# A change to a kernel

A Trainium2 kernel in Tile. Each change is traced through the code before it is run; then its result is given, and at the end why.

## The inputs

From the reference program:

~~~python
D_MODEL = 2048
BATCH = 1
SEQ = 256
DEPTH = 2
HEAD_DIM = 128
ROPE_THETA = 500000.0
ROPE_DIM = HEAD_DIM // 4
N_MEM = 256
X_HEADS = 4
MOBA_HEADS = 8
MOBA_BLOCK = 256
MOBA_TOPK = 3
MOBA_QCHUNK = 32
NSA_HEADS = 8
NSA_GROUPS = 2
NSA_CMP_LEN = 32
NSA_CMP_STRIDE = 16
NSA_SEL_LEN = 64
NSA_TOPK = 16
NSA_WINDOW = 512
NSA_QCHUNK = 64
WIN_QBLOCK = 128
RET_HEADS = 8
RET_DK = 256
RET_DV = 512
RET_CHUNK = 128
RET_THETA = 10000.0
D_FF = 5632
CONV_WIDTH = 3
N_EVEN = (DEPTH + 1) // 2
N_ODD = DEPTH // 2
RMS_EPS = 1e-6
NEG = -1e30
FORCE = 1e9
AB_SIZES = (MOBA_HEADS * HEAD_DIM,) * 3 + (NSA_HEADS * HEAD_DIM,) + (NSA_GROUPS * HEAD_DIM,) * 6 + (NSA_HEADS * 3,)
AB_COLS = sum(AB_SIZES)
C_SIZES = (RET_HEADS * RET_DK,) * 2 + (RET_HEADS * RET_DV,) * 2
C_COLS = sum(C_SIZES)
kernel_name = 'hybrid_moba_nsa_retention_convffn'
~~~

The reference program's inputs, by name, type and shape:

~~~text
x: float32 [1, 256, 2048]
mem: float32 [1, 256, 2048]
positions: int32 [1, 256]
norm_mix: float32 [2, 2048]
norm_cross: float32 [2, 2048]
norm_ffn: float32 [2, 2048]
norm_mem: float32 [2048]
norm_final: float32 [2048]
w_in_ab: float32 [1, 2048, 5656]
cmp_pe_k: float32 [1, 32, 128]
cmp_w1_k: float32 [1, 4096, 128]
cmp_w2_k: float32 [1, 128, 128]
cmp_pe_v: float32 [1, 32, 128]
cmp_w1_v: float32 [1, 4096, 128]
cmp_w2_v: float32 [1, 128, 128]
w_out_ab: float32 [1, 2048, 2048]
w_in_c: float32 [1, 2048, 12288]
ret_gn: float32 [1, 8, 512]
w_out_c: float32 [1, 4096, 2048]
w_q_x: float32 [2, 2048, 512]
w_kv_x: float32 [2, 2048, 1024]
w_o_x: float32 [2, 512, 2048]
w_up: float32 [2, 2048, 11264]
conv_w: float32 [2, 3, 11264]
conv_b: float32 [2, 11264]
w_down: float32 [2, 5632, 2048]
~~~

## The kernel

This version passes the check below.

~~~python
from contextlib import ExitStack
from collections import deque
from itertools import chain
import numpy as np
import concourse.bass as bass
import concourse.tile as tile
from concourse import mybir
from concourse._compat import with_exitstack
from concourse.masks import make_identity
F32 = mybir.dt.float32
F32R = mybir.dt.float32r
BF16 = mybir.dt.bfloat16
I32 = mybir.dt.int32
AF = mybir.ActivationFunctionType
ALU = mybir.AluOpType
AX = mybir.AxisListType
P = 128
S = 256
D = 2048
ND = D // P
EPS = 1e-6
NEG = -1e30
D_FF = 5632
NFF = D_FF // P
RET_HEADS = 8
FFN_CHUNKS = (6, 6, 8, 8, 8, 8)
MAGIC = 12582912.0
PAR, PAR_END = {}, 0
for _name, _n in (("mix", 32), ("cross", 32), ("mem", 16), ("ffn", 32), ("gn", 32), ("pe_k", 32),
                  ("pe_v", 32), ("conv0", 352), ("conv1", 352)):
    PAR[_name] = (PAR_END, PAR_END + _n)
    PAR_END += _n
def cols(c0, c1, n):
    return [(c, n) for c in range(c0, c1, n)]
WIDTHS = {
    "w_in_ab": cols(0, 2048, 256) + cols(2048, 3072, 512) + cols(3072, 5376, 256) + [(5376, 280)],
    "w_in_c": cols(0, 4096, 256) + cols(4096, 8192, 512) + cols(8192, 12288, 256),
    "w_up": cols(0, 2 * D_FF, 256),
    "w_q_x": cols(0, 512, 256),
    "w_kv_x": cols(0, 512, 256) + [(512, 512)],
    "w_out_ab": cols(0, D, 512),
    "w_out_c": cols(0, D, 512),
    "w_o_x": cols(0, D, 512),
    "w_down": cols(0, D, 512),
}
PI_IN = 3.1415925
def pieces(value, n, bits, top):
    out, rest, q = [], float(value), float(top)
    for _ in range(n):
        p = np.floor(rest / q) * q
        out.append(float(p))
        rest -= p
        q /= 2.0**bits
    out.append(float(np.float32(rest)))
    return out
@with_exitstack
def hybrid_kernel(ctx: ExitStack, tc: tile.TileContext, a, out):
    nc = tc.nc
    pe, act, dve, pool = nc.tensor, nc.scalar, nc.vector, nc.gpsimd
    sb = ctx.enter_context(tc.tile_pool(name="sb", bufs=1))
    ps = ctx.enter_context(tc.tile_pool(name="ps", bufs=1, space=bass.MemoryType.PSUM))
    count = [0]
    def new(shape, dt=F32, tag=None, bufs=1):
        count[0] += 1
        name = f"t{count[0]}"
        return sb.tile(shape, dt, name=name, tag=tag or name, bufs=bufs)
    def work(shape=(P, S), tag="w", bufs=12):
        return new(list(shape), F32, tag, bufs)
    def long():
        return new([P, 512], F32, "long", 9)
    def small(n):
        return new([P, n], F32, "small", 12)
    def acc_tile():
        count[0] += 1
        return ps.tile([P, 2, 512], F32, name=f"acc{count[0]}", tag="acc", bufs=2)
    def bank():
        count[0] += 1
        return ps.tile([P, 512], F32, name=f"bank{count[0]}", tag="bank", bufs=4)
    def slab_tile():
        return new([P, 2 * S], F32R, "xs", 32)
    ident = new([P, P])
    make_identity(nc, ident)
    ones = new([P, P])
    pool.memset(ones, 1.0)
    eps = new([P, 1])
    pool.memset(eps, EPS)
    ident_bf = new([P, P], BF16)
    def raw_tile():
        return new([P, 1024], F32, "raw", 4)
    par = new([P, PAR_END])
    def load_par(eng, *names):
        c0, c1 = PAR[names[0]][0], PAR[names[-1]][1]
        eng.dma_start(par[:, c0:c1], a["par"][:, c0:c1])
    def gain(name):
        return par[:, PAR[name][0] : PAR[name][1]]
    conv = [gain(f"conv{l}").rearrange("p (i j) -> p i j", i=4) for l in range(2)]
    def slabs4(name, i, dst, eng):
        eng.dma_start(dst, a[name][:, i * 4 * S : (i + 1) * 4 * S].rearrange("p (s t) -> p s t", t=S))
    class Norm:
        def __init__(self):
            self.sq = new([P, 8], F32, "sq", 2)
        def add(self, t, g):
            junk = new([P, 512], F32, "p", 7)
            act.activation(junk, part(t, g), AF.Square, accum_out=self.sq[:, 4 * t + g : 4 * t + g + 1])
        def column(self):
            v = small(2)
            dve.tensor_reduce(v, self.sq.rearrange("p (t i) -> p t i", t=2), axis=AX.X, op=ALU.add)
            self.c = rsqrt_of(v, D)
            return self.c
        def row_steps(self):
            self.r = new([P, S], F32, "rstd", 2)
            self.column()
            yield
            yield
            act.activation(self.r, on_rows(self.c), AF.Copy)
    def rsqrt_col(sums, n):
        b = bank()
        for t in range(2):
            pe.matmul(b[:, t : t + 1], sums[:, t * P : (t + 1) * P], ones[:, 0:1], start=True, stop=True)
        return rsqrt_of(b[:, 0:2], n)
    def rsqrt_of(sums, n, r=None):
        v = small(2)
        dve.tensor_scalar(v, sums, 1.0 / n, EPS, op0=ALU.mult, op1=ALU.add)
        i = new([P, 2], I32, "smalli", 4)
        dve.tensor_scalar(i, v.bitcast(I32), 1, None, op0=ALU.logical_shift_right)
        r = r.bitcast(I32) if r is not None else new([P, 2], I32, "rcol", 4)
        dve.tensor_scalar(r, i, -1.0, 1597463007.0, op0=ALU.mult, op1=ALU.add)
        r = r.bitcast(F32)
        dve.tensor_scalar_mul(v, v, -0.5)
        for _ in range(3):
            q = small(2)
            dve.tensor_mul(q, r, r)
            dve.tensor_mul(q, q, v)
            dve.scalar_tensor_tensor(r, q, 1.5, r, op0=ALU.add, op1=ALU.mult)
        return r
    def on_rows(col):
        b = bank()
        for t in range(2):
            pe.matmul(b[:, t * P : (t + 1) * P], col[:, t : t + 1].to_broadcast([P, P]), ident, start=True, stop=True)
        return b[:, 0:S]
    def xhat_hi(x, h, gcol):
        act.activation(x[:, 0:S], h, AF.Copy, scale=gcol)
    def xhat_lo(x, h, gcol):
        dve.scalar_tensor_tensor(x[:, S:], h, gcol, x[:, 0:S].bitcast(F32), op0=ALU.mult, op1=ALU.subtract)
    def xhat(h, gcol):
        x = slab_tile()
        xhat_hi(x, h, gcol)
        xhat_lo(x, h, gcol)
        return x
    def split(src):
        x = slab_tile()
        act.activation(x[:, 0:S], src, AF.Copy)
        dve.tensor_sub(x[:, S:], src, x[:, 0:S].bitcast(F32))
        return x
    class Weight:
        def __init__(self, name, k, layer=0):
            self.flat, self.k = a[name][layer], k
        def part(self, s, m, c0, ncol):
            o = self.k * c0 + s * P * ncol
            return self.flat[o : o + P * m * ncol].rearrange("(p f) -> p f", p=P)
    def weights(w, s0, ns, c0, ncol):
        per = 1024 // ncol
        for r0 in range(0, ns, per):
            m = min(per, ns - r0)
            raw, hi, lo = raw_tile(), new([P, 1024], F32R, "whi", 4), new([P, 1024], F32R, "wlo", 4)
            nc.sync.dma_start(raw[:, 0 : m * ncol], w.part(s0 + r0, m, c0, ncol))
            act.activation(hi[:, 0 : m * ncol], raw[:, 0 : m * ncol], AF.Copy)
            dve.tensor_sub(lo[:, 0 : m * ncol], raw[:, 0 : m * ncol], hi[:, 0 : m * ncol].bitcast(F32))
            for i in range(m):
                yield hi[:, i * ncol : (i + 1) * ncol], lo[:, i * ncol : (i + 1) * ncol]
    def product_b(w, xs, c0, evac, s0=0, n=2):
        run(product_b_steps(weights(w, s0, len(xs), c0, 2 * P), xs, evac), n=n)
    side = deque()
    def pump(n=2):
        for g in [side[i] for i in range(min(n, len(side)))]:
            if next(g, run) is run:
                side.remove(g)
    def run(*gens, n=2):
        gens = list(gens)
        while gens:
            for g in list(gens):
                if next(g, run) is run:
                    gens.remove(g)
                pump(n)
    def product_b_steps(ws, xs, evac, step=4, n=None, turn=True):
        acc = acc_tile()
        n = n or len(xs)
        for i, k0 in enumerate(range(0, n, step)):
            ks = range(k0, min(k0 + step, n))
            parts = [next(ws) for _ in ks]
            last = ks[-1] == n - 1
            kj = [(k, j) for k in ks for j in range(2)]
            jk = [(k, j) for j in range(2) for k in ks]
            def upper(order, end):
                for k, j in order:
                    pe.matmul(acc[:, j, :], parts[k - k0][0][:, j * P : (j + 1) * P], xs[k], start=(k == 0),
                              stop=(end and k == n - 1))
            def lower(order, end):
                for k, j in order:
                    pe.matmul(acc[:, j, 0:S], parts[k - k0][1][:, j * P : (j + 1) * P], xs[k][:, 0:S], start=False,
                              stop=(end and k == n - 1))
            if turn and i % 2:
                lower(kj, False)
                upper(jk if last else kj, last)
            else:
                upper(kj, False)
                lower(jk if last else kj, last)
            if not last:
                yield
        for j in range(2):
            evac(j, acc[:, j, :])
    def product_a(w, xs, c0, ncol, evac, n=2):
        run(product_a_steps(w, xs, c0, ncol, evac), n=n)
    def product_a_steps(w, xs, c0, ncol, evac, s0=0, ws=None, n=None):
        n = n or len(xs)
        ws = ws or weights(w, s0, n, c0, ncol)
        acc = acc_tile()
        for k in range(n):
            hi, lo = next(ws)
            for t in range(2):
                o = acc[:, t, 0:ncol]
                xh = xs[k][:, t * P : (t + 1) * P]
                xl = xs[k][:, S + t * P : S + (t + 1) * P]
                pe.matmul(o, xh, hi, start=(k == 0), stop=False)
                pe.matmul(o, xh, lo, start=False, stop=False)
                pe.matmul(o, xl, hi, start=False, stop=(k == n - 1))
            if (k + 1) % max(1, 1024 // ncol) == 0 and k < n - 1:
                yield
        for t in range(2):
            evac(t, acc[:, t, 0:ncol])
    def halves(acc):
        t = work()
        act.activation(t, acc[:, S:], AF.Copy)
        u = work()
        dve.tensor_add(u, acc[:, 0:S], t)
        return u
    def into(dst, acc, row):
        dve.tensor_mul(dst, halves(acc), row)
    res = [new([P, D]) for _ in range(2)]
    def part(t, g):
        return res[t][:, 512 * g : 512 * g + 512]
    def feed(norm, xs, gains):
        def turn(g):
            yield
            yield
            for s in range(4 * g, 4 * g + 4):
                b = bank()
                for t in range(2):
                    pe.transpose(b[:, t * P : (t + 1) * P], res[t][:, s * P : (s + 1) * P], ident)
                xs[s] = xhat(b[:, 0:S], gains[:, s : s + 1])
        def f(g):
            for t in range(2):
                norm.add(t, g)
            side.append(turn(g))
        return f
    w_ab = Weight("w_in_ab", D)
    xs_mix = []
    x_in = [long().rearrange("p (s t) -> p s t", t=S) for _ in range(ND // 2)]
    held = [[], []]
    ready = [deque(), deque()]
    first = [product_b_steps(iter(ready[i].popleft, None), xs_mix, lambda j, acc, i=i: held[i].append(halves(acc)), n=ND, turn=False)
             for i in range(2)]
    sums = None
    def load_x(h):
        nc.sync.dma_start(x_in[h].rearrange("p s t -> p (s t)"), a["x"][:, 2 * h * S : (2 * h + 2) * S])
    act.activation(new([P, 1]), eps, AF.Copy, scale=eps)
    engines = {mybir.EngineType.Activation, mybir.EngineType.DVE, mybir.EngineType.PE}
    with tc.manual_schedule(engines=engines):
        load_par(nc.sync, "mix")
        first_raw = raw_tile()
        for h in range(2):
            load_x(h)
            nc.sync.dma_start(first_raw[:, 512 * h : 512 * h + 512], w_ab.part(0, 4, 4096, 256)[:, 512 * h : 512 * h + 512])
        for i in range(5):
            if i < 4:
                raws = [first_raw if i == 0 else raw_tile(), raw_tile()]
                his = [new([P, 1024], F32R, "whi", 4) for _ in range(2)]
                los = [new([P, 1024], F32R, "wlo", 4) for _ in range(2)]
                for q in range(2):
                    if i or q:
                        nc.sync.dma_start(raws[q], w_ab.part(4 * i, 4, 4096 + 256 * q, 256))
                for h in {0: (2, 3), 1: (4, 5, 6, 7)}.get(i, ()):
                    load_x(h)
                for k in range(4):
                    s = 4 * i + k
                    xs_mix.append(slab_tile())
                    g = gain("mix")[:, s : s + 1]
                    xhat_hi(xs_mix[s], x_in[s // 2][:, s % 2, :], g)
                    c = slice(k * 256, k * 256 + 256)
                    if i == 0:
                        dve.tensor_copy(his[0][:, c], raws[0][:, c])
                    xhat_lo(xs_mix[s], x_in[s // 2][:, s % 2, :], g)
                for q in range(2):
                    if i or q:
                        act.activation(his[q], raws[q], AF.Copy)
                    dve.tensor_sub(los[q], raws[q], his[q].bitcast(F32))
                    ready[q].extend((his[q][:, c : c + 256], los[q][:, c : c + 256]) for c in range(0, 1024, 256))
            if i > 0:
                for g in first:
                    next(g, None)
            if i < 4:
                for h in range(2):
                    x2 = x_in[2 * i + h].rearrange("p s t -> p (s t)")
                    if sums is None:
                        sums = long()
                        act.activation(sums, x2, AF.Square)
                    else:
                        sq = long()
                        act.activation(sq, x2, AF.Square)
                        dve.tensor_add(sums, sums, sq)
    col = new([P, 2])
    row = new([P, S], F32, "rstd", 2)
    kcv = [long().rearrange("p (g n) -> p g n", g=2) for _ in range(2)]
    tri = new([P, P], BF16)
    cmask = new([P, 2, 16])
    def setup_steps():
        load_par(pool, "cross", "pe_v")
        tri_f = work((P, P))
        pool.dma_start(tri_f, a["c_tri"])
        dve.tensor_copy(tri, tri_f)
        dve.tensor_copy(ident_bf, ident)
        pool.dma_start(cmask, a["c_cmask"])
        yield
        load_par(pool, "conv0", "conv1")
        for t in range(2):
            nc.sync.dma_start(res[t], a["rows"][t * P : (t + 1) * P, :])
    sin_l, cos_l = {}, {}
    def angle_steps(l):
        posi = new([P, S], I32, "w", 12)
        pool.dma_start(posi, a["positions"][0].partition_broadcast(P))
        yield
        yield
        x, y, k = work(), work(), work()
        dve.tensor_copy(k, posi)
        dve.tensor_scalar_mul(x, k, cst[:, 1 - l : 2 - l])
        for period, parts in ((two_pi * 4096, pieces(two_pi * 4096, 6, 7, 256.0)),
                              (two_pi, pieces(two_pi, 4, 7, 2.0**-4))):
            dve.tensor_scalar(k, x, 1.0 / period, MAGIC, op0=ALU.mult, op1=ALU.add)
            dve.tensor_scalar(k, k, MAGIC, None, op0=ALU.subtract)
            for i, c in enumerate(parts):
                dve.scalar_tensor_tensor(x, k, -c, x, op0=ALU.mult, op1=ALU.add)
                if i % 3 == 2:
                    yield
        dve.tensor_scalar(y, x, np.pi / 2, -two_pi, op0=ALU.is_gt, op1=ALU.mult)
        dve.scalar_tensor_tensor(y, x, np.pi / 2, y, op0=ALU.add, op1=ALU.add)
        for src, dst in ((x, sin_l), (y, cos_l)):
            dve.tensor_scalar(src, src, PI_IN, -PI_IN, op0=ALU.min, op1=ALU.max)
            dst[l] = new([P, S]) if l else new([P, S], F32, "k", 12)
            act.activation(dst[l], src, AF.Sin)
    two_pi = 2.0 * np.pi
    cst = new([P, 4])
    pool.dma_start(cst, a["c_cols"])
    def softmax(s, spans, scale=1.0, gate=None):
        p = new([P, 512], F32, "p", 7)
        nm, sm, r = small(2), small(2), small(2)
        for t, (c0, c1) in enumerate(spans):
            dve.tensor_reduce(nm[:, t : t + 1], s[:, c0:c1], axis=AX.X, op=ALU.max, negate=True)
        if scale != 1.0:
            dve.tensor_scalar_mul(nm, nm, scale)
        for t, (c0, c1) in enumerate(spans):
            act.activation(p[:, c0:c1], s[:, c0:c1], AF.Exp, bias=nm[:, t : t + 1], scale=scale,
                           accum_out=sm[:, t : t + 1])
        dve.reciprocal(r, sm)
        if gate is not None:
            dve.tensor_mul(r, r, gate)
        for t, (c0, c1) in enumerate(spans):
            dve.tensor_scalar_mul(p[:, c0:c1], p[:, c0:c1], r[:, t : t + 1])
        return p
    def transposed(p, blocks, width):
        b = bank()
        for i, (t, kb) in enumerate(blocks):
            c = t * width + kb * P
            pe.transpose(b[:, i * P : (i + 1) * P], p[:, c : c + P], ident)
        n = len(blocks) * P
        pt = new([P, 512], F32, "p", 7)
        act.activation(pt[:, 0:n], b[:, 0:n], AF.Copy)
        return pt
    CAUSAL = ((0, P), (P, 3 * P))
    def causal(q, k, gate=None):
        s = bank()
        pe.matmul(s[:, 0:P], q[:, 0:P], k[:, 0:P], start=True, stop=False)
        pe.matmul(s[:, 0:P], ident_bf, tri, start=False, stop=True)
        pe.matmul(s[:, P : 3 * P], q[:, P:], k, start=True, stop=False)
        pe.matmul(s[:, 2 * P : 3 * P], ident_bf, tri, start=False, stop=True)
        return softmax(s, CAUSAL, 1.0, gate)
    def causal_t(p):
        return transposed(p, [(0, 0), (0, 1), (0, 2)], 0)
    def pv(o, v, pt, c0, first=True, last=True):
        pe.matmul(o[:, 0:S], v[0][:, c0 : c0 + P], pt[:, 0:S], start=first, stop=False)
        pe.matmul(o[:, P:S], v[1][:, c0 : c0 + P], pt[:, S : 3 * P], start=False, stop=last)
    mem_rms = []
    def mem_part(i):
        m = raw_tile()
        nc.sync.dma_start(m, a["mem"][:, 4 * i * S : (4 * i + 4) * S])
        return m
    def mem_rms_steps():
        total = new([P, S])
        for i in range(4):
            m = mem_part(i)
            act.activation(m, m, AF.Square)
            dve.tensor_add(m[:, 0:512], m[:, 0:512], m[:, 512:])
            if i == 0:
                dve.tensor_add(total, m[:, 0:S], m[:, S : 2 * S])
            else:
                dve.tensor_add(m[:, 0:S], m[:, 0:S], m[:, S : 2 * S])
                dve.tensor_add(total, total, m[:, 0:S])
            yield
            yield
        c = new([P, 2])
        b = bank()
        for t in range(2):
            pe.matmul(b[:, t : t + 1], total[:, t * P : (t + 1) * P], ones[:, 0:1], start=True, stop=True)
        rsqrt_of(b[:, 0:2], D, c)
        yield
        yield
        act.activation(total, on_rows(c), AF.Copy)
        mem_rms.extend((total, c))
    def cross(l, xs, norm, head_done):
        scale = P**-0.5
        qt, kt = [], []
        def ev_q(j, acc):
            q = new([P, S], F32, "k", 12)
            into(q, acc, norm.r)
            qt.append(q)
        xm = []
        w_q, w_kv, w_o = Weight("w_q_x", D, l), Weight("w_kv_x", D, l), Weight("w_o_x", 512, l)
        def mem_steps():
            for i in range(4):
                m = mem_part(i)
                for s in range(4):
                    xm.append(xhat(m[:, s * S : (s + 1) * S], gain("mem")[:, 4 * i + s : 4 * i + s + 1]))
                yield
        side.extend((norm.row_steps(), mem_steps()))
        run(*[product_b_steps(weights(w_q, 0, ND, 2 * P * blk, 2 * P), xs, ev_q) for blk in range(2)], n=4)
        def ev_k(j, acc):
            k = new([P, S], F32, "k", 12)
            into(k, acc, mem_rms[0])
            kt.append(k)
        os, vs = [None] * 4, []
        def head(h):
            yield
            s = bank()
            for t in range(2):
                pe.matmul(s[:, t * S : (t + 1) * S], qt[h][:, t * P : (t + 1) * P], kt[h], start=True, stop=True)
            p = softmax(s, ((0, S), (S, 2 * S)), scale)
            yield
            yield
            yield
            pt = transposed(p, [(t, kb) for kb in range(2) for t in range(2)], S)
            while not vs:
                yield
            o = bank()
            for kb in range(2):
                pe.matmul(o[:, 0:S], vs[kb][:, h * P : (h + 1) * P], pt[:, kb * S : (kb + 1) * S], start=(kb == 0), stop=(kb == 1))
            os[h] = split(o[:, 0:S])
        for blk in range(2):
            product_b(w_kv, xm, blk * 2 * P, ev_k, n=4)
            side.extend(head(2 * blk + i) for i in range(2))
        v = [long(), long()]
        product_a(w_kv, xm, 512, 512, lambda t, acc: act.activation(v[t], acc, AF.Copy, scale=mem_rms[1][:, t : t + 1]),
                  n=4)
        vs.extend(v)
        while side:
            pump(4)
        out_product(w_o, os, 0, head_done)
    def residual(g, done=None):
        def ev(t, acc):
            dve.tensor_add(part(t, g), part(t, g), acc)
            if t and done is not None:
                done(g)
        return ev
    def out_product(w, xs, s0, done=None):
        for g in range(4):
            run(product_a_steps(w, xs, 512 * g, 512, residual(g, done), s0=s0))
    def mixer_ab(xs, row, col, kcv):
        w = w_ab
        scale = P**-0.5
        cos_k, cos_q, row_q = new([P, S], F32, "tabs", 3), new([P, S], F32, "tabs", 3), new([P, S], F32, "tabs", 3)
        sin_k = new([32, S])
        def start_steps():
            b = bank()
            for t in range(2):
                for h in range(2):
                    c = h * S + t * P
                    pe.matmul(b[:, t : t + 1], sums[:, c : c + P], ones[:, 0:1], start=(h == 0), stop=(h == 1))
            rsqrt_of(b[:, 0:2], D, col)
            yield
            yield
            act.activation(row, on_rows(col), AF.Copy)
            for i in range(2):
                for j in range(2):
                    dve.tensor_mul(kcv[i][:, j, :], held[i][j], row)
            yield from angle_steps(0)
            dve.tensor_copy(cos_k, row)
            dve.tensor_mul(cos_k[0:32, :], row[0:32, :], cos_l[0][0:32, :])
            dve.tensor_scalar_mul(cos_q, cos_k, scale)
            dve.tensor_scalar_mul(row_q, row, scale)
            dve.scalar_tensor_tensor(sin_k, sin_l[0][0:32, :], cst[0:32, 2:3], row[0:32, :], op0=ALU.mult, op1=ALU.mult)
        swap = [(i + 16) % 32 for i in range(32)]
        def rotated(dst, u, isq):
            m = work()
            dve.stream_shuffle(m[0:32, :], u[0:32, :], swap)
            dve.tensor_mul(dst, u, cos_q if isq else cos_k)
            dve.scalar_tensor_tensor(m[0:32, :], m[0:32, :], scale if isq else 1.0, sin_k, op0=ALU.mult, op1=ALU.mult)
            dve.tensor_add(dst[0:32, :], dst[0:32, :], m[0:32, :])
        def block(c0, ev):
            product_b(w, xs, c0, ev)
        def compress(i, kind, t, done):
            w1 = a["cmp_w1_" + kind][0].rearrange("(l d) j -> d l j", d=P)
            rs = []
            for f in range(8):
                r = new([P, 512], F32, "xs", 32).rearrange("p (l j) -> p l j", j=P)
                nc.sync.dma_start(r, w1[:, 4 * f : 4 * f + 4, :])
                rs.append(r)
            for _ in range(4):
                yield
            v = t.rearrange("p g (n l) -> p l g n", l=16)
            es = []
            for f in range(2):
                pe_t = gain("pe_" + kind)[:, 16 * f : 16 * f + 16]
                e = long()[:, 0:480].rearrange("p (l g n) -> p l g n", l=16, g=2)
                for g in range(2):
                    dve.tensor_add(e[:, :, g, :], v[:, :, g, f : f + 15], pe_t.unsqueeze(2).to_broadcast([P, 16, 15]))
                es.append(e)
            hp = bank()
            w2 = new([P, P], F32, "cmp_w2", 1)
            nc.sync.dma_start(w2, a["cmp_w2_" + kind][0])
            for f in range(4):
                yield
                for li in range(8):
                    ll = 8 * f + li
                    pe.matmul(hp[:, 0:30], rs[ll // 4][:, ll % 4, :], es[f // 2][:, ll % 16].rearrange("p g n -> p (g n)"),
                              start=(ll == 0), stop=(ll == 31))
            ex = small(32)
            act.activation(ex[:, 0:30], hp[:, 0:30], AF.Exp, scale=-1.0)
            dve.tensor_scalar_add(ex[:, 0:30], ex[:, 0:30], 1.0)
            dve.reciprocal(ex[:, 0:30], ex[:, 0:30])
            if kind == "k":
                hs = small(32)
                dve.tensor_mul(hs[:, 0:30], hp[:, 0:30], ex[:, 0:30])
                yield
                yield
                b = bank()
                pe.matmul(b[:, 0:30], w2, hs[:, 0:30], start=True, stop=True)
                kc = new([P, 2, 15])
                dve.tensor_copy(kc.rearrange("p g n -> p (g n)"), b[:, 0:30])
                done.append(kc)
            else:
                hss = []
                for g in range(2):
                    hs = new([P, 4, 32], F32, "cmp_hs", 2)
                    pool.memset(hs, 0.0)
                    for r in range(4):
                        dve.tensor_mul(hs[:, r, 0:15], hp[:, 15 * g : 15 * g + 15], ex[:, 15 * g : 15 * g + 15])
                    hss.append(hs)
                yield
                yield
                vcs = []
                for g in range(2):
                    b = bank()
                    pe.matmul(b[:, 0:P], hss[g].rearrange("p r n -> p (r n)"), w2, start=True, stop=True)
                    vc = new([P, P])
                    dve.tensor_copy(vc, b[:, 0:P])
                    vcs.append(vc)
                done.append(vcs)
        vs = long().rearrange("p (t c) -> p t c", t=2)
        vw = long().rearrange("p (t c) -> p t c", t=2)
        ks = [long().rearrange("p (g n) -> p g n", g=2) for _ in range(2)]
        gate = new([P, 2, 24])
        def ev_w(t, acc):
            act.activation(vw[:, t, :], acc[:, 0:256], AF.Copy, scale=col[:, t : t + 1])
            dve.tensor_scalar(gate[:, t, :], acc[:, 256:280], col[:, t : t + 1], -1.0, op0=ALU.mult, op1=ALU.mult)
        comp = []
        side.extend((start_steps(), setup_steps()))
        side.append(compress(0, "k", kcv[0], comp))
        product_a(w, xs, 4864, 256, lambda t, acc: act.activation(vs[:, t, :], acc, AF.Copy, scale=col[:, t : t + 1]))
        product_a(w, xs, 5376, 280, ev_w)
        act.activation(gate, gate, AF.Exp)
        dve.tensor_scalar_add(gate, gate, 1.0)
        dve.reciprocal(gate, gate)
        side.append(compress(1, "v", kcv[1], comp))
        block(4608, lambda j, acc: rotated(ks[0][:, j, :], halves(acc), False))
        block(5120, lambda j, acc: rotated(ks[1][:, j, :], halves(acc), False))
        gate_v = gate.rearrange("p t (h c) -> p t h c", c=3)
        def nsa_queries(g, blk, qr, qu):
            def ev(j, acc):
                u = halves(acc)
                q0 = new([P, S], F32, "k", 12)
                dve.tensor_mul(q0, u, row_q)
                q1 = new([P, S], F32, "k", 12)
                rotated(q1, u, True)
                qu.append(q0)
                qr.append(q1)
            block(3072 + (2 * g + blk) * 2 * P, ev)
        def nsa_group(g, qr, qu):
            yield
            yield
            while not comp:
                yield
            sc = bank()
            scv = sc[:, 0:128].rearrange("p (t r n) -> p t r n", t=2, r=4)
            for t in range(2):
                for r in range(4):
                    pe.matmul(scv[:, t, r, 0:15], qu[r][:, t * P : (t + 1) * P], comp[0][:, g, :], start=True, stop=True)
            e = work((P, 2, 4, 16))
            pcp = work((P, 2, 4, 32))
            pool.memset(pcp, 0.0)
            for t in range(2):
                dve.tensor_add(e[:, t, :, 0:15], scv[:, t, :, 0:15],
                               cmask[:, t, 0:15].unsqueeze(1).to_broadcast([P, 4, 15]))
            mx = small(8)
            mxv = mx.rearrange("p (t r) -> p t r", t=2)
            dve.tensor_reduce(mxv, e[:, :, :, 0:15], axis=AX.X, op=ALU.max)
            dve.tensor_scalar_max(mx, mx, -1e29)
            for t in range(2):
                dve.tensor_sub(e[:, t, :, 0:15], e[:, t, :, 0:15],
                               mxv[:, t, :].unsqueeze(2).to_broadcast([P, 4, 15]))
            act.activation(e[:, :, :, 0:15], e[:, :, :, 0:15], AF.Exp)
            sm = small(8)
            smv = sm.rearrange("p (t r) -> p t r", t=2)
            dve.tensor_reduce(smv, e[:, :, :, 0:15], axis=AX.X, op=ALU.add)
            dve.tensor_scalar_max(sm, sm, 1e-30)
            dve.reciprocal(sm, sm)
            dve.tensor_mul(smv, smv, gate_v[:, :, 4 * g : 4 * g + 4, 0])
            for t in range(2):
                dve.tensor_mul(pcp[:, t, :, 0:15], e[:, t, :, 0:15],
                               smv[:, t, :].unsqueeze(2).to_broadcast([P, 4, 15]))
            side.extend(nsa_head(g, r, qr[r]) for r in range(4))
            yield
            yield
            yield
            b = bank()
            for t in range(2):
                pe.transpose(b[:, t * P : (t + 1) * P], pcp[:, t].rearrange("p r n -> p (r n)"), ident)
            pct = work()
            dve.tensor_copy(pct, b[:, 0:S])
            pcts[g] = pct
        def nsa_head(g, r, q):
            h = 4 * g + r
            p_s = causal(q, ks[0][:, g, :], gate_v[:, :, h, 1])
            p_w = causal(q, ks[1][:, g, :], gate_v[:, :, h, 2])
            yield
            yield
            t_s = causal_t(p_s)
            yield
            t_w = causal_t(p_w)
            yield
            while len(comp) < 2:
                yield
            vc = comp[1]
            o = bank()
            pe.matmul(o[:, 0:S], vc[g][32 * r : 32 * r + 32, :], pcts[g][32 * r : 32 * r + 32, :], start=True, stop=False)
            pv(o, (vs[:, 0], vs[:, 1]), t_s, g * P, first=False, last=False)
            pv(o, (vw[:, 0], vw[:, 1]), t_w, g * P, first=False)
            os[8 + h] = split(o[:, 0:S])
        def moba_head(i, q, k, v):
            yield
            yield
            p = causal(q, k)
            yield
            yield
            t = causal_t(p)
            yield
            o = bank()
            pv(o, v, t, (i % 4) * P)
            os[i] = split(o[:, 0:S])
        os, pcts = [None] * 16, {}
        for g in range(2):
            qr, qu = [], []
            for blk in range(2):
                nsa_queries(g, blk, qr, qu)
            side.append(nsa_group(g, qr, qu))
        for quad in range(2):
            v = [long(), long()]
            product_a(w, xs, 2048 + quad * 512, 512,
                      lambda t, acc: act.activation(v[t], acc, AF.Copy, scale=col[:, t : t + 1]))
            for pair in range(2):
                i0 = 4 * quad + 2 * pair
                qs, kk = [], []
                def evq(j, acc):
                    q = new([P, S], F32, "k", 12)
                    rotated(q, halves(acc), True)
                    qs.append(q)
                def evk(j, acc):
                    k = new([P, S], F32, "k", 12)
                    rotated(k, halves(acc), False)
                    kk.append(k)
                block(i0 * P, evq)
                block(1024 + i0 * P, evk)
                side.extend(moba_head(i0 + j, qs[j], kk[j], v) for j in range(2))
        order = list(range(8, 16)) + list(range(0, 8))
        return order, os
    def ffn(l, xs, norm, done):
        side.append(norm.row_steps())
        cp = conv[l]
        w_up, w_down = Weight("w_up", D, l), Weight("w_down", D_FF, l)
        def convolved(acc, j):
            t = work()
            act.activation(t, acc[:, S:], AF.Copy)
            u = long()[:, 0 : S + 2]
            pool.memset(u[:, 0:2], 0.0)
            dve.tensor_add(t, acc[:, 0:S], t)
            dve.tensor_mul(u[:, 2:], t, norm.r)
            c = work()
            act.activation(c, u[:, 2:], AF.Identity, bias=cp[:, 3, j : j + 1], scale=cp[:, 2, j : j + 1])
            dve.scalar_tensor_tensor(c, u[:, 1 : S + 1], cp[:, 1, j : j + 1], c, op0=ALU.mult, op1=ALU.add)
            dve.scalar_tensor_tensor(c, u[:, 0:S], cp[:, 0, j : j + 1], c, op0=ALU.mult, op1=ALU.add)
            return c
        def up(s0, n):
            os = []
            for pair in range(n // 2):
                j0 = s0 + 2 * pair
                gs = []
                def ev_gate(j, acc):
                    c = convolved(acc, j0 + j)
                    sg = new([P, S], F32, "k", 12)
                    act.activation(sg, c, AF.Silu)
                    gs.append(sg)
                def ev_val(j, acc):
                    c = convolved(acc, NFF + j0 + j)
                    dve.tensor_mul(c, c, gs[j])
                    os.append(split(c))
                product_b(w_up, xs, j0 * P, ev_gate, n=4)
                product_b(w_up, xs, (NFF + j0) * P, ev_val)
            return os
        s0, prev = 0, None
        for n in FFN_CHUNKS:
            os = up(s0, n)
            if prev is not None:
                out_product(w_down, prev[1], prev[0])
            prev = (s0, os)
            s0 += n
        out_product(w_down, prev[1], prev[0], done)
    def mixer_c(xs, norm, done):
        w = Weight("w_in_c", D)
        w_out = Weight("w_out_c", 2 * D)
        cos_r, sin_r = new([P, S], F32, "tabs", 3), new([P, S], F32, "tabs", 3)
        def start_steps():
            yield from norm.row_steps()
            dve.tensor_mul(cos_r, cos_l[1], norm.r)
            dve.tensor_mul(sin_r, sin_l[1], norm.r)
        side.append(start_steps())
        def rot_block(c0):
            us = []
            product_b(w, xs, c0, lambda j, acc: us.append(halves(acc)))
            r = long().rearrange("p (d n) -> p d n", d=2)
            m = work()
            dve.tensor_mul(r[:, 0, :], us[0], cos_r)
            dve.tensor_mul(m, us[1], sin_r)
            dve.tensor_sub(r[:, 0, :], r[:, 0, :], m)
            m = work()
            dve.tensor_mul(r[:, 1, :], us[0], sin_r)
            dve.tensor_mul(m, us[1], cos_r)
            dve.tensor_add(r[:, 1, :], r[:, 1, :], m)
            return r
        def head(h):
            dec = new([P, S], F32, "k", 12)
            pool.dma_start(dec, a["c_decay"][h])
            q = rot_block(h * 2 * P)
            k = rot_block(D + h * 2 * P)
            v = [long(), long()]
            def ev_v(t, acc):
                sm = small(1)
                act.activation(v[t], acc, AF.Identity, scale=norm.c[:, t : t + 1], accum_out=sm)
                dve.tensor_scalar_mul(sm, sm, -1.0 / 512)
                dve.tensor_scalar_add(v[t], v[t], sm)
            product_a(w, xs, 2 * D + h * 512, 512, ev_v)
            sgs = []
            y = [long(), long()]
            def ev_g(j, acc):
                u = work()
                into(u, acc, norm.r)
                g = new([P, S], F32, "k", 12)
                act.activation(g, u, AF.Silu)
                sgs.append(g)
            def attend():
                sp = bank()
                for d in range(2):
                    pe.matmul(sp[:, 0:S], k[:, d, 0:P], q[:, d, :], start=(d == 0), stop=(d == 1))
                for d in range(2):
                    pe.matmul(sp[:, S : S + P], k[:, d, P:], q[:, d, P:], start=(d == 0), stop=(d == 1))
                pr = new([P, 512], F32, "p", 7)
                dve.tensor_mul(pr[:, 0:S], sp[:, 0:S], dec)
                dve.tensor_mul(pr[:, S : S + P], sp[:, S : S + P], dec[:, 0:P])
                yield
                ssq = None
                for half in range(2):
                    b = bank()
                    for i in range(2):
                        c0 = (2 * half + i) * P
                        o = b[:, i * S : (i + 1) * S]
                        pe.matmul(o, v[0][:, c0 : c0 + P], pr[:, 0:S], start=True, stop=False)
                        pe.matmul(o[:, P:], v[1][:, c0 : c0 + P], pr[:, S : S + P], start=False, stop=True)
                    act.activation(y[half], b, AF.Copy)
                    sq = new([P, 512], F32, "p", 7)
                    act.activation(sq, b, AF.Square)
                    part = work()
                    dve.tensor_add(part, sq[:, 0:S], sq[:, S:])
                    if half:
                        dve.tensor_add(ssq, ssq, part)
                    else:
                        ssq = part
                yield
                yield
                c = rsqrt_col(ssq, 512)
                yield
                yield
                yield
                rs = work()
                act.activation(rs, on_rows(c), AF.Copy)
                for s in range(4):
                    ys = y[s // 2][:, s % 2 * S : (s % 2 + 1) * S]
                    dve.scalar_tensor_tensor(ys, ys, gain("gn")[:, 4 * h + s : 4 * h + s + 1], rs, op0=ALU.mult, op1=ALU.mult)
            side.append(attend())
            for blk in range(2):
                product_b(w, xs, 2 * D + 4096 + h * 512 + blk * 2 * P, ev_g)
            assert not side
            os = []
            for s in range(4):
                z = work()
                dve.tensor_mul(z, y[s // 2][:, s % 2 * S : (s % 2 + 1) * S], sgs[s])
                os.append(split(z))
            return os
        prev = None
        for hp in range(RET_HEADS // 2):
            os = head(2 * hp) + head(2 * hp + 1)
            if prev is not None:
                out_product(w_out, prev[1], prev[0])
            prev = (8 * hp, os)
        out_product(w_out, prev[1], prev[0], done)
    class Ordered:
        def __init__(self, order, os):
            self.order, self.os = order, os
        def __getitem__(self, k):
            return self.os[self.order[k]]
    def stage(gains):
        norm, xs = Norm(), [None] * ND
        return norm, xs, feed(norm, xs, gains)
    def mix_out(g, os, done):
        w = Weight("w_out_ab", D)
        ws = chain(weights(w, 8, 8, g * 512, 512), weights(w, 0, 8, g * 512, 512))
        return product_a_steps(None, os, 0, 512, residual(g, done), ws=ws, n=ND)
    def layers():
        os = Ordered(*mixer_ab(xs_mix, row, col, kcv))
        norm, xs, done = stage(gain("cross"))
        run(mix_out(0, os, done), mix_out(1, os, done))
        assert not any(x is None for x in os.os)
        side.extend((angle_steps(1), mem_rms_steps()))
        for g in range(2, 4):
            run(mix_out(g, os, done), n=4)
        n_ffn, xs_f, done = stage(gain("ffn"))
        cross(0, xs, norm, done)
        n_mix, xs_m, done = stage(gain("mix")[:, ND:])
        ffn(0, xs_f, n_ffn, done)
        norm, xs, done = stage(gain("cross")[:, ND:])
        mixer_c(xs_m, n_mix, done)
        n_ffn, xs_f, done = stage(gain("ffn")[:, ND:])
        cross(1, xs, norm, done)
        norm = Norm()
        gains = [long() for _ in range(4)]
        for g in range(4):
            pool.dma_start(gains[g], a["norm_final"][g * 512 : (g + 1) * 512].partition_broadcast(P))
        ys = {}
        def final(g):
            for t in range(2):
                norm.add(t, g)
                ys[t, g] = new([P, 512], F32, "xs", 32)
                dve.tensor_mul(ys[t, g], part(t, g), gains[g])
        ffn(1, xs_f, n_ffn, final)
        c = norm.column()
        for g in range(4):
            for t in range(2):
                y = ys[t, g]
                if t == 0:
                    dve.tensor_scalar_mul(y, y, c[:, t : t + 1])
                else:
                    act.activation(y, y, AF.Copy, scale=c[:, t : t + 1])
                (nc.sync if t == 0 else act).dma_start(out[0, t * P : (t + 1) * P, g * 512 : (g + 1) * 512], y)
    with tc.manual_schedule(engines={mybir.EngineType.PE}):
        layers()
def constants():
    q, k = np.arange(P)[:, None], np.arange(P)[None, :]
    tri = np.where(k <= q, 0.0, NEG).astype(np.float32)
    tok = np.arange(2)[None, :, None] * P + np.arange(P)[:, None, None]
    cmask = np.where(np.arange(16)[None, None, :] * 16 + 31 <= tok, 0.0, NEG).astype(np.float32)
    def inv(theta, half):
        e = -np.arange(half, dtype=np.float32) / np.float32(half)
        return np.power(np.float64(np.float32(theta)), e.astype(np.float64)).astype(np.float32)
    cols = np.zeros((P, 4), np.float32)
    cols[:, 0] = inv(10000.0, 128)
    cols[:, 1] = inv(500000.0, 16)[np.arange(P) % 16]
    cols[:, 2] = np.where(np.arange(P) % 32 < 16, -1.0, 1.0)
    g = 1.0 - 2.0 ** (-5.0 - np.arange(RET_HEADS))
    n, m = np.arange(2 * P)[None, None, :], np.arange(P)[None, :, None]
    decay = np.where(n >= m, g[:, None, None] ** np.maximum(n - m, 0), 0.0) / 16.0
    return {"c_tri": tri, "c_cmask": cmask, "c_cols": cols, "c_decay": decay.astype(np.float32)}
def columns(v):
    return np.ascontiguousarray(v.reshape(-1, P).T)
def features(v):
    return np.ascontiguousarray(v[0].T.reshape(ND, P, S).transpose(1, 0, 2).reshape(P, ND * S))
def laid_out(name, w):
    groups = FFN_CHUNKS if name == "w_down" else (w.shape[1] // P,)
    out = []
    for c0, n in WIDTHS[name]:
        s0 = 0
        for g in groups:
            for r0 in range(0, g, 1024 // n):
                m = min(1024 // n, g - r0)
                r = (s0 + r0) * P
                part = w[:, r : r + m * P, c0 : c0 + n].reshape(-1, m, P, n).transpose(0, 2, 1, 3)
                out.append(part.reshape(-1, m * P * n))
            s0 += g
    return np.concatenate(out, axis=1)
def arranged(inputs):
    data = {k: np.ascontiguousarray(inputs[k]) for k in ("positions", "cmp_w1_k", "cmp_w2_k", "cmp_w1_v", "cmp_w2_v")}
    data["x"], data["mem"] = features(inputs["x"]), features(inputs["mem"])
    data["rows"], data["norm_final"] = np.ascontiguousarray(inputs["x"][0]), np.ascontiguousarray(inputs["norm_final"])
    par = {"mix": inputs["norm_mix"], "cross": inputs["norm_cross"], "mem": inputs["norm_mem"], "ffn": inputs["norm_ffn"],
           "gn": inputs["ret_gn"], "pe_k": inputs["cmp_pe_k"], "pe_v": inputs["cmp_pe_v"]}
    for l in range(2):
        par[f"conv{l}"] = np.concatenate([inputs["conv_w"][l], inputs["conv_b"][l][None]])
    data["par"] = np.concatenate([columns(par[k]) for k in PAR], axis=1)
    for name in WIDTHS:
        data[name] = laid_out(name, inputs[name])
    return data
def kernel(**inputs):
    import concourse.bacc as _bacc
    from concourse.bass_utils import run_bass_kernel_spmd as _run
    nc = _bacc.Bacc("TRN2", target_bir_lowering=False, num_devices=1)
    arrays, args = {}, {}
    data = arranged({k: np.asarray(v) for k, v in inputs.items()})
    data.update(constants())
    for name, v in data.items():
        arrays[f"in_{name}_dram"] = v
        args[name] = nc.dram_tensor(f"in_{name}_dram", v.shape, mybir.dt.from_np(v.dtype), kind="ExternalInput").ap()
    out = nc.dram_tensor("out_0_dram", (1, S, D), F32, kind="ExternalOutput").ap()
    with tile.TileContext(nc) as tc:
        hybrid_kernel(tc, args, out)
    r = _run(nc, [arrays], core_ids=[0])
    return r.results[0]["out_0_dram"]
~~~

## The check

Each version is built for the chip and then run in the instruction-level simulator with its race detector on. The run must end, and the outputs must be finite and agree with the reference within bounds. A version can fail by a data race, a semaphore race, a deadlock, NaN or inf, wrong values, a read of memory that it has not written, or a refusal by the build. The simulator fills memory that was never written with NaN and refuses most reads of bytes that still belong to an earlier tile. Tile gives a tile its slot at its first write; tiles of one tag take their slots in the order in which the code first writes them, while other ready work may be reordered; a deadlock over slots is found when the kernel is built. The race detector takes semaphore waits and drains, with what follows from them, as order. Queue order serves between TensorE's matmuls and transposes, except in the row-tile case below; on another engine it does not order a compute instruction's write after an earlier compute instruction's read, whatever the distance. It also counts as data races, when nothing orders them, two engines on one PSUM bank and 32-partition quadrant, reads included; two matmuls from different row tiles of one tiling mode into one bank and quadrant; and two Pool instructions in which different Q7 cores both read or both write the same 16 partitions, the cores being counted from each operand's start partition. A wait on an engine's compute instruction covers its earlier compute instructions. Most reads of SBUF or PSUM bytes last written under another tensor's name are refused, padding included.

## Change 1, to the kernel above

~~~diff
--- before.py
+++ after.py
@@ -23,7 +23,7 @@
 D_FF = 5632
 NFF = D_FF // P
 RET_HEADS = 8
-FFN_CHUNKS = (6, 6, 8, 8, 8, 8)
+FFN_CHUNKS = (8, 8, 8, 8, 6, 4, 2)
 MAGIC = 12582912.0
 PAR, PAR_END = {}, 0
 for _name, _n in (("mix", 32), ("cross", 32), ("mem", 16), ("ffn", 32), ("gn", 32), ("pe_k", 32),
@@ -118,17 +118,17 @@
         for t in range(2):
             pe.matmul(b[:, t : t + 1], sums[:, t * P : (t + 1) * P], ones[:, 0:1], start=True, stop=True)
         return rsqrt_of(b[:, 0:2], n)
-    def rsqrt_of(sums, n, r=None):
-        v = small(2)
+    def rsqrt_of(sums, n, r=None, m=2):
+        v = small(2)[:, 0:m]
         dve.tensor_scalar(v, sums, 1.0 / n, EPS, op0=ALU.mult, op1=ALU.add)
-        i = new([P, 2], I32, "smalli", 4)
+        i = new([P, 2], I32, "smalli", 4)[:, 0:m]
         dve.tensor_scalar(i, v.bitcast(I32), 1, None, op0=ALU.logical_shift_right)
-        r = r.bitcast(I32) if r is not None else new([P, 2], I32, "rcol", 4)
+        r = r.bitcast(I32) if r is not None else new([P, 2], I32, "rcol", 4)[:, 0:m]
         dve.tensor_scalar(r, i, -1.0, 1597463007.0, op0=ALU.mult, op1=ALU.add)
         r = r.bitcast(F32)
         dve.tensor_scalar_mul(v, v, -0.5)
         for _ in range(3):
-            q = small(2)
+            q = small(2)[:, 0:m]
             dve.tensor_mul(q, r, r)
             dve.tensor_mul(q, q, v)
             dve.scalar_tensor_tensor(r, q, 1.5, r, op0=ALU.add, op1=ALU.mult)
@@ -690,7 +690,7 @@
                 side.extend(moba_head(i0 + j, qs[j], kk[j], v) for j in range(2))
         order = list(range(8, 16)) + list(range(0, 8))
         return order, os
-    def ffn(l, xs, norm, done):
+    def ffn(l, xs, norm, done=None, last=None):
         side.append(norm.row_steps())
         cp = conv[l]
         w_up, w_down = Weight("w_up", D, l), Weight("w_down", D_FF, l)
@@ -730,7 +730,10 @@
                 out_product(w_down, prev[1], prev[0])
             prev = (s0, os)
             s0 += n
-        out_product(w_down, prev[1], prev[0], done)
+        if last is None:
+            out_product(w_down, prev[1], prev[0], done)
+        else:
+            last(w_down, prev[1], prev[0])
     def mixer_c(xs, norm, done):
         w = Weight("w_in_c", D)
         w_out = Weight("w_out_c", 2 * D)
@@ -860,22 +863,45 @@
         gains = [long() for _ in range(4)]
         for g in range(4):
             pool.dma_start(gains[g], a["norm_final"][g * 512 : (g + 1) * 512].partition_broadcast(P))
-        ys = {}
-        def final(g):
+        def finish(w, xs, s0):
+            ns = len(xs)
+            ws = []
+            for g in range(4):
+                raw = raw_tile()
+                nc.sync.dma_start(raw[:, 0 : ns * 512], w.part(s0, ns, 512 * g, 512))
+                for k in range(ns):
+                    hi, lo = new([P, 512], F32R, "xs", 32), new([P, 512], F32R, "xs", 32)
+                    r = raw[:, 512 * k : 512 * k + 512]
+                    act.activation(hi, r, AF.Copy)
+                    dve.tensor_sub(lo, r, hi.bitcast(F32))
+                    ws.append((hi, lo))
+            accs = [acc_tile(), acc_tile()]
+            outs = {0: [a[:, i, :] for a in accs for i in range(2)], 1: [bank() for _ in range(4)]}
             for t in range(2):
-                norm.add(t, g)
-                ys[t, g] = new([P, 512], F32, "xs", 32)
-                dve.tensor_mul(ys[t, g], part(t, g), gains[g])
-        ffn(1, xs_f, n_ffn, final)
-        c = norm.column()
-        for g in range(4):
-            for t in range(2):
-                y = ys[t, g]
-                if t == 0:
-                    dve.tensor_scalar_mul(y, y, c[:, t : t + 1])
-                else:
-                    act.activation(y, y, AF.Copy, scale=c[:, t : t + 1])
-                (nc.sync if t == 0 else act).dma_start(out[0, t * P : (t + 1) * P, g * 512 : (g + 1) * 512], y)
+                ys = []
+                for g in range(4):
+                    o = outs[t][g]
+                    for k in range(ns):
+                        hi, lo = ws[g * ns + k]
+                        xh, xl = xs[k][:, t * P : (t + 1) * P], xs[k][:, S + t * P : S + (t + 1) * P]
+                        pe.matmul(o, xh, hi, start=(k == 0), stop=False)
+                        pe.matmul(o, xh, lo, start=False, stop=False)
+                        pe.matmul(o, xl, hi, start=False, stop=(k == ns - 1))
+                    residual(g)(t, o)
+                    norm.add(t, g)
+                    y = new([P, 512], F32, "xs", 32)
+                    dve.tensor_mul(y, part(t, g), gains[g])
+                    ys.append(y)
+                v = small(2)[:, 0:1]
+                dve.tensor_reduce(v, norm.sq[:, 4 * t : 4 * t + 4], axis=AX.X, op=ALU.add)
+                c = rsqrt_of(v, D, m=1)
+                for g, y in enumerate(ys):
+                    if g % 2:
+                        act.activation(y, y, AF.Copy, scale=c)
+                    else:
+                        dve.tensor_scalar_mul(y, y, c)
+                    (act if g % 2 else nc.sync).dma_start(out[0, t * P : (t + 1) * P, g * 512 : (g + 1) * 512], y)
+        ffn(1, xs_f, n_ffn, last=finish)
     with tc.manual_schedule(engines={mybir.EngineType.PE}):
         layers()
 def constants():
~~~

### Trace

**Step 1: the hunks in order.**
- `FFN_CHUNKS` goes from (6, 6, 8, 8, 8, 8) to (8, 8, 8, 8, 6, 4, 2). It drives `laid_out` for `w_down`, the loop in `ffn` for both layers, the length of each `os`, and tag "xs".
- `rsqrt_of` gains `m=2` and slices v, i, r and q to `[:, 0:m]` (tags "small", "smalli", "rcol").
- `ffn` gains `done=None, last=None`; the last product goes either to `out_product` or to `last`.
- The tail of `layers` loses `final`, `norm.column()` and the output loop. It gains `finish`: four raw tiles, 16 "xs" weight tiles, two "acc" tiles, four "bank" tiles, eight "xs" result tiles, and a statistic per row half.

**Step 2: does the host layout of `w_down` still match?** The sum is 8+8+8+8+6+4+2 = 44 = `NFF`. All sizes are even, and `1024 // 512` is 2, so both `laid_out` and `weights` cut pairs of row blocks at the same places. For the last chunk s0 = 42 and `w.part(42, 2, 512*g, 512)` starts at `k*c0 + 42*P*512` and covers P*1024 elements, ending at 44*P*512 of that column group. It is in bounds and matches the packed form.

**Step 3: do 32 "xs" slots suffice inside `ffn`?** `xs_f` has 16 slabs; the current and previous chunk hold at most 8 + 8. That makes 32, the same peak as the 8, 8 neighbours of the older list. The first pair now reaches 32 directly. The four `os` slabs of `cross` have their last reads in its `out_product`, issued before, so their release precedes the need. No cycle appears.

**Step 4: `rsqrt_of` with m.** For m=2 the slices are whole tiles. For m=1 each slice is [P, 1], and `v.bitcast(I32)` keeps the 4-byte width. Every column read is written first by the preceding line. This closes.

**Step 5: the host-side generators and the last chunk in layer 0.** `ffn(0, xs_f, n_ffn, done)` has `last=None`, so it ends in `out_product(w_down, prev[1], prev[0], done)` with 2 slabs instead of 8. The question is whether the pumping of `side` still gets far enough, since the code order of emission comes from it.

`product_a_steps` yields on `(k + 1) % max(1, 1024 // ncol) == 0 and k < n - 1`. With n = 8 it yields at k = 1, 3, 5, so `run` pumps four times per column group. With n = 2, k = 1 fails `k < n - 1`: no yield at all, and `run` pumps once per group, with n=2.

Each `done(g)` does `side.append(turn(g))` while the product's single `next` is running. `turn` has two yields, so it needs three advances to make `xs[4g..4g+3]`. `pump(2)` takes the first two entries only. At this point `side` was empty, `norm.row_steps()` of this `ffn` having ended long before. By hand:
- g=0: T0 reaches 1.
- g=1: T0 2, T1 1.
- g=2: T0 3 and is removed, T1 2; T2 is third in line and does not move.
- g=3: T1 3 and is removed, T2 1; T3 does not move.

`side` is left as [T2 at 1, T3 at 0].

**Step 6: the entry to `mixer_c`.** `side.append(start_steps())` gives [T2, T3, St]. `head(0)` calls `rot_block(0)`, whose `product_b(w, xs, c0, ...)` has the default n=2. `product_b_steps` over 16 slabs with step 4 makes four `next` calls, three ending at `if not last: yield` and one ending the generator, so four pumps.
- next 1 reads `xs[0..3]` (T0 made them). pump 1: T2 2, T3 1.
- next 2 reads `xs[4..7]` (T1). pump 2: T2 3, `xs[8..11]` made, removed; T3 2.
- next 3 reads `xs[8..11]`, present. pump 3 takes [T3, St]: T3 3, `xs[12..15]` made, removed; St 1.
- next 4 reads `xs[12..15]`, present, and runs the evacuation. pump 4: St 2.

No `None` slab is met, so that suspicion closes by `xs[s] = xhat(...)` in time, with nothing to spare.

**Step 7: where is St after two advances?** `start_steps` begins with `yield from norm.row_steps()`. Advance 1 runs `self.r = new(...)`, `self.column()` and stops at the first yield. Advance 2 stops at the second yield. Only advance 3 would run `act.activation(self.r, on_rows(self.c), AF.Copy)`, then `dve.tensor_mul(cos_r, cos_l[1], norm.r)` and the same for `sin_r`.

After `product_b` returns, `rot_block` goes straight on with `dve.tensor_mul(r[:, 0, :], us[0], cos_r)` and `dve.tensor_mul(m, us[1], sin_r)`. No pump stands between. Hence `cos_r` and `sin_r` are read in code order before any write to either. Both are fresh tiles of tag "tabs", whose three slots earlier held `cos_k`, `cos_q` and `row_q`. A tile has a slot only from its first write, and dependencies are formed from accesses in code order, so nothing makes the multiply wait for the later write.

**Step 8: does the older list avoid this, so that the count is right?** With 8 slabs and four pumps per group, each earlier turn ends inside the next group's pumps, and only T3 at 1 remains. Pump 1 gives T3 2, St 1; pump 2 finishes T3 and gives St 2; pump 3 finishes St. `cos_r` is then written before the read. The counting agrees with a passing kernel, and the change to a last chunk of 2 is what removes the pumps.

**Step 9: the remaining places in `finish`.** The last `up(42, 2)` runs before it. Live "xs" tiles are 2 + 16 + 8 = 26, under 32. Four raw tiles fit `bufs` 4. `accs` uses two "acc" slots and `outs[1]` four "bank" slots. Each group starts with `start=(k == 0)` and owns its whole 2 KiB bank, so the Trainium skill's PSUM rule that such a start clears the written bits of the bank (PSUM, Partial Sum Buffer) harms no neighbour. `a` in the list comprehension is local to it. `norm.sq[:, 4*t : 4*t+4]` is filled by four `norm.add(t, g)` before the reduction. Per-partition scalars are [P, 1]. Nothing fails here.

**Step 10: weighing.** The one fault is fixed by the Python emission order, so no schedule avoids it: the first `rot_block` of `mixer_c` reads `cos_r` and `sin_r` before `start_steps` writes them. The forecast is a refusal for reading a tile never written. A second form, a build deadlock over the "tabs" slot or NaN from stale bytes, is less likely as the reported class.

Verdict before the run: it reads memory that it has not written, or goes out of bounds (chance of passing: 4 in 100).

### Result

The version read memory that it had not written, or went out of bounds.

~~~text
RuntimeError: Attempt to read data for sbuf tensor t2386_12053 (id: 2155) accessed memory that's potentially conflicting with
  - t84_377 (line 66, id: 87)
~~~

## Trying a fix

Step 7 found this fault. Counting `new` calls makes `t84` `row_q`, an earlier "tabs" tile; `t2386` is likely `cos_r`, read before its write. `start_steps` needs a third advance inside the first `rot_block`; pumping four generators there supplies it and keeps the chunk list.

~~~diff
--- before.py
+++ after.py
@@ -746,5 +746,5 @@
         def rot_block(c0):
             us = []
-            product_b(w, xs, c0, lambda j, acc: us.append(halves(acc)))
+            product_b(w, xs, c0, lambda j, acc: us.append(halves(acc)), n=4)
             r = long().rearrange("p (d n) -> p d n", d=2)
             m = work()
~~~

With `n=4`, `side` holds T2 at 1, T3 at 0 and St. Pump 1 gives 2, 1, 1; pump 2 ends T2 and gives 2, 2; pump 3 ends T3 and St. Slabs 8 to 11 and 12 to 15 still come before their reads, and both tables precede the multiplies. Later heads start with `side` empty. The remaining risk is a fault in `finish` that the stopped run never reached, though the build passed over it. Chance of passing: 88 in 100.

The patched version passed the check.

The run confirms that a third advance of `start_steps` before the multiplies is enough; the patched version was not run on a chip. The patch cures the fault by emitting both table writes before their reads. No part of the change is given up, and `finish` ran and passed. The last `out_product` of `ffn(0, ...)`, pumped with `n=4`, is by count another place to mend; no run tried it.

## Why change 1 failed

The rule, from the check and the message: most reads of bytes still another tile's are refused, this multiply's among them, and a tile has a slot only from its first write. In the passing kernel the last chunk of 8 protected these lines: T3 stood at one on entry, so the third pump finished `start_steps`. By the code, a chip would multiply with stale bytes; that is not run.

The trace in hindsight. Steps 5 to 7 decided it: the pumps per group, the advances left to `start_steps`, then the multiply. Recounted, these hold, as does step 8's count for the older list. The sums 44 and 26 hold too.

The result settles step 10's doubt between a refused read, a slot deadlock and NaN: the build finished and the read was refused. Step 7's words on how dependencies form rest on the builder rather than a printed line; the message agrees with them. The patched version keeps the chunk list, `finish` and the m=1 statistic, which supports steps 2, 3, 4 and 9.

To carry over. When a change shortens a product whose loop also advances queued generators, recount the advances up to the first use of each tile they write, on every path that shares the constant, here both layers.
